# A change to a kernel

A Trainium2 kernel in raw Bass. Each change is traced through the code before it is run; then its result is given, and at the end why.

## The inputs

From the reference program:

~~~python
D_MODEL = 1024
BATCH = 1
SEQ = 512
DEPTH = 1
DEC_BATCH = 8
DEC_SEQ = 4
PAST_LEN = 2048
PAGE_SIZE = 128
POOL_WINDOWS = (2, 4, 8, 16)
N_POOL_GROUPS = len(POOL_WINDOWS)
POOL_GROUP = D_MODEL // 8
POOL_WIDTH = N_POOL_GROUPS * POOL_GROUP
POOL_BUF = max(POOL_WINDOWS) - 1
N_HEADS = 8
N_KV_HEADS = 2
HEAD_DIM = 64
GROUP = N_HEADS // N_KV_HEADS
Q_WIDTH = N_HEADS * HEAD_DIM
KV_WIDTH = N_KV_HEADS * HEAD_DIM
WINDOW = 128
ROPE_THETA = 10000.0
N_BRANCH = 2
IN_WIDTH = POOL_WIDTH + Q_WIDTH + 2 * KV_WIDTH + N_BRANCH * D_MODEL
D_FF = ((8 * D_MODEL // 3 + 127) // 128) * 128
ALPHA = (2.0 * DEPTH) ** 0.25
BETA = (8.0 * DEPTH) ** -0.25
LN_EPS = 1e-5
NEG_INF = -1e30
kernel_name = "hybrid_pool_swa_macaron_deepnorm_step"
_drawn_inputs = setup_inputs
def setup_inputs(seed: int = 0) -> dict:
    key = jax.random.key(seed)
    ks = jax.random.split(key, 32)
    f32 = jnp.float32
    wb = min(WINDOW, PAST_LEN)
    def nrm(k, shape, scale):
        return jax.random.normal(k, shape, f32) * scale
    L = DEPTH
    return {
        "x_prompt": nrm(ks[0], (BATCH, SEQ, D_MODEL), 1.0),
        "x_sample": nrm(ks[1], (DEC_BATCH, DEC_SEQ, D_MODEL), 1.0),
        "cache_pool_u": nrm(ks[2], (L, DEC_BATCH, POOL_BUF, POOL_WIDTH), 1.0),
        "cache_k_win": nrm(ks[3], (L, DEC_BATCH, wb, N_KV_HEADS, HEAD_DIM), 1.0),
        "cache_v_win": nrm(ks[4], (L, DEC_BATCH, wb, N_KV_HEADS, HEAD_DIM), 1.0),
        "w_in": nrm(ks[5], (L, D_MODEL, IN_WIDTH), D_MODEL ** -0.5),
        "pool_w_grp": nrm(ks[6], (L, N_POOL_GROUPS, POOL_GROUP, POOL_GROUP), POOL_GROUP ** -0.5),
        "pool_scale": 1.0 + nrm(ks[7], (L, POOL_WIDTH), 0.1),
        "attn_sinks": nrm(ks[8], (L, N_HEADS), 0.5),
        "w_pool_out": nrm(ks[9], (L, POOL_WIDTH, D_MODEL), POOL_WIDTH ** -0.5),
        "w_attn_out": nrm(ks[10], (L, Q_WIDTH, D_MODEL), Q_WIDTH ** -0.5),
        "w_out": nrm(ks[11], (L, D_MODEL, D_MODEL), BETA * D_MODEL ** -0.5),
        "ffn1_w1": nrm(ks[12], (L, D_MODEL, D_FF), D_MODEL ** -0.5),
        "ffn1_w3": nrm(ks[13], (L, D_MODEL, D_FF), D_MODEL ** -0.5),
        "ffn1_w2": nrm(ks[14], (L, D_FF, D_MODEL), BETA * D_FF ** -0.5),
        "ffn2_w1": nrm(ks[15], (L, D_MODEL, D_FF), D_MODEL ** -0.5),
        "ffn2_w3": nrm(ks[16], (L, D_MODEL, D_FF), D_MODEL ** -0.5),
        "ffn2_w2": nrm(ks[17], (L, D_FF, D_MODEL), BETA * D_FF ** -0.5),
        "ln1_g": 1.0 + nrm(ks[18], (L, D_MODEL), 0.02),
        "ln1_b": nrm(ks[19], (L, D_MODEL), 0.02),
        "ln2_g": 1.0 + nrm(ks[20], (L, D_MODEL), 0.02),
        "ln2_b": nrm(ks[21], (L, D_MODEL), 0.02),
        "ln3_g": 1.0 + nrm(ks[22], (L, D_MODEL), 0.02),
        "ln3_b": nrm(ks[23], (L, D_MODEL), 0.02),
    }
def setup_inputs(seed=0):
    import zlib
    import numpy as np
    out = dict(_drawn_inputs(seed))
    spreads = {}
    factors = {'attn_sinks': 48.981,
     'ln1_g': 2.865,
     'ln1_b': 2.783,
     'ln2_g': 7.78,
     'ln2_b': 16.409,
     'ln3_g': 22.589,
     'ln3_b': 23.235}
    for name, (base, spread) in spreads.items():
        noise = np.random.default_rng([zlib.crc32(name.encode()), seed]).standard_normal(out[name].shape)
        drawn = base * np.exp(spread * noise) if base else spread * noise
        out[name] = __import__('jax').numpy.asarray(drawn.astype(out[name].dtype))
    for name, factor in factors.items():
        out[name] = (out[name] * factor).astype(out[name].dtype)
    return out
~~~

## The kernel

This version passes the check below. Parts that the changes do not touch are left out, as marked.

~~~python
from contextlib import ExitStack
import numpy as np
import concourse.bass as bass
from concourse import mybir
P = 128
D = 1024
KD = D // P
SEQ = 512
DB, DS = 8, 4
NS = DB * DS
T = SEQ + NS
C = T // 2
# ... lines 13 to 17 left out
NG = len(WINDOWS)
BUF = 15
SEG = BUF + DS
LINE = BUF + SEQ + DB * SEG
H, KV, HD = 8, 2, 64
GQ = H // KV
WIN = 128
NBLK = SEQ // WIN
CTXK = DB * WIN
SKEYS = CTXK + NS
# ... lines 28 to 33 left out
SLOTS = 4
RAWS = 4
# ... lines 36 to 44 left out
F32 = mybir.dt.float32
F32R = mybir.dt.float32r
ALU = mybir.AluOpType
# ... lines 48 to 53 stand in the diff
          18: ["PV2"], 19: ["Sa"], 20.5: ["Sb"], 21: ["T3"], 22: ["PV3"], 24: ["Ta"], 25: ["Tb"], 27: ["PVs"]}
POOLED_AT = {7: (3, 2), 8: (1, 0)}
# ... lines 56 to 70 left out
def program(nc, a, out):
    ctx = ExitStack()
    with ctx:
        def sb(name, shape, dt=F32, where=None):
            return (where or ctx).enter_context(nc.sbuf_tensor(name, shape, dt))
        def sem(name):
            return ctx.enter_context(nc.semaphore(name))
        act_hi = sb("act_hi", [P, KD, T], F32R)
        act_lo = sb("act_lo", [P, KD, T], F32R)
        y = sb("y", [P, KD, T])
        ring_hi = sb("ring_hi", [P, SLOTS, KD, P], F32R)
        ring_lo = sb("ring_lo", [P, SLOTS, KD, P], F32R)
        raw = sb("raw", [P, RAWS, KD, P])
        band = sb("band", [P, 2 * WIN])
        smask = sb("smask", [P, SKEYS])
        ident = sb("ident", [P, P])
# ... lines 87 to 103 left out
        MAX, NEG_MAX, SINK, SUM, DEN, REC = range(6)
        with ExitStack() as ffn_mem:
# ... lines 106 to 108 left out
            with ExitStack() as x_mem:
                xin = sb("xin", [P, len(TOK_TILES), D], F32, x_mem)
# ... lines 111 to 142 left out
        uctx = p1[:, 0:POOLW]
        rows_u = p0[:, 0:2 * POOLW].rearrange("p (a n) -> p a n", a=2)
# ... lines 145 to 151 stand in the diff
        mixer_in = sem("mixer_in")
        hi_done = sem("hi_done")
        lo_done = sem("lo_done")
        mm_done = [sem(f"mm_done{c}") for c in range(2)]
# ... lines 156 to 173 left out
        aff_done = [sem(f"aff_done{c}") for c in range(2)]
        act_ready = [sem(f"act_ready{c}") for c in range(2)]
# ... lines 176 to 181 stand in the diff
        q_new_done = sem("q_new_done")
        z_done = sem("z_done")
# ... lines 184 to 192 left out
        side_stored = sem("side_stored")
        stored = sem("stored")
# ... lines 195 to 200 stand in the diff
                    return KD if (u - base) % (UP + DOWN) < UP else KF
            m = u - MIX_BASE
# ... lines 203 to 228 left out
        def _(sp):
            def w_tiles(w, k0, kn):
                return w[0, k0 * P:(k0 + kn) * P, :].rearrange("(k p) n -> p k n", p=P)
            def load(slot, src, kn, cols):
                first = kn // 2 if kn <= KD else KD
                sp.dma_start(raw[:, slot, 0:first, :], src[:, 0:first, cols]).then_inc(raw_in[slot], 16)
                dst = raw[:, slot, first:kn, :] if kn <= KD else ext_raw[:, slot, :, :]
                sp.dma_start(dst, src[:, first:kn, cols]).then_inc(raw_in[slot], 16)
            def raw_free(u):
                if not isinstance(u, int) or u >= RAWS:
                    sp.wait_ge(lo_done, u - (RAWS - 1))
            def ffn_loads(base, w1, w3, w2):
                w1k, w3k = w_tiles(w1, 0, KD), w_tiles(w3, 0, KD)
# ... lines 242 to 247 stand in the diff
                                 slice(c0 + n // 2 * P, c0 + (n // 2 + 1) * P))
                    with sp.Fori(1, (KF - 1) // 2) as i:
                        for n in range(4):
                            raw_free(i * 4 + (b + 2 + n))
                            load((b + 2 + n) % RAWS, (w1k, w3k)[n % 2], KD,
                                 bass.ds(i * (2 * P) + (c0 + (1 + n // 2) * P), P))
                    w2k = w_tiles(w2, half * KF, KF)
                    with sp.Fori(0, DOWN // 4) as o:
# ... lines 256 to 268 stand in the diff
            wo_k = w_tiles(a["w_out"], 0, KD)
            first_cols = [g * P for g in reversed(range(NG))] + [VOFF, KOFF]
            for m in range(MIX1):
# ... lines 272 to 275 left out
                if m < U_Q:
                    load(slot, win_k, KD, slice(first_cols[m], first_cols[m] + P))
                elif m < U_GA:
                    for kv in range(KV):
                        c0 = QOFF + kv * GQ * HD + (m - U_Q) * HD
                        sp.dma_start(raw[:, slot, :, kv * HD:(kv + 1) * HD],
                                     win_k[:, :, c0:c0 + HD]).then_inc(raw_in[slot], 16)
                elif not is_proj(m):
                    c0 = GOFF + (m >= U_GB) * D + o * P
                    load(slot, win_k, KD, slice(c0, c0 + P))
                elif m < U_GB:
                    load(slot, wpo_k, NG, slice(o * P, o * P + P))
                else:
                    for kv in range(KV):
                        src = a["w_attn_out"][0, kv * GQ * HD:(kv + 1) * GQ * HD, o * P:o * P + P]
                        sp.dma_start(raw[kv * HD:(kv + 1) * HD, slot, 0:GQ, :],
                                     src.rearrange("(j d) n -> d j n", d=HD)).then_inc(raw_in[slot], 16)
            for o in range(KD):
                raw_free(WO_BASE + o)
                load((WO_BASE + o) % RAWS, wo_k, KD, slice(o * P, o * P + P))
            ffn_loads(FFN2_BASE, a["ffn2_w1"], a["ffn2_w3"], a["ffn2_w2"])
            for i, (t0, n, _) in enumerate(TOK_TILES):
                sp.wait_ge(yout_done, i + 4)
                if i >= 3:
                    sp.wait_ge(yout_v_done, i - 2)
                dst = out["y_prompt"][0, t0:t0 + n, :] if t0 < SEQ else out["y_sample"].rearrange("b t d -> (b t) d")
                sp.dma_start(dst, xin[0:n, i, :]).then_inc(stored, 16)
            sp.wait_ge(stored, 16 * len(TOK_TILES))
# ... lines 304 to 310 stand in the diff
            pool.dma_start(p0[6 * KD:VEC_ROWS, 0:P], a["pool_scale"][0].rearrange("(g p) -> g p", p=P)) \
                .then_inc(vec_in, 16)
            loads = [(mean_w[:, :], a["c_mean"]), (band[:, :], a["c_band"]), (smask[:, :], a["c_smask"]),
                     (sinks[:, :], a["attn_sinks"][0:1, :].broadcast_to([P, H]))]
            for j in range(GQ):
                src = a["attn_sinks"][0:1, :].rearrange("a (k j) -> a j k", j=GQ)[:, j, :]
                loads.append((sinks_s[j * NS:(j + 1) * NS, :], src.broadcast_to([NS, KV])))
            assert len(loads) == CONST_DMAS
            for dst, src in loads:
                pool.dma_start(dst, src, allow_slow_non_contiguous=True).then_inc(consts_in, 16)
            def norm_sums(l, c, o):
                if 1 <= o < KD - 1:
# ... lines 323 to 325 left out
                    elif l:
# ... lines 327 to 329 left out
                    first = y[:, 0, tok(c)] if o == 1 else fsum[:, c, :]
                    pool.tensor_tensor(fsum[:, c, :], first, y[:, o, tok(c)], ALU.add).then_inc(fsum_done[c], 1)
# ... lines 332 to 341 left out
            pool.wait_ge(mm_done[0], UP)
            for name, src, n in (("k_win_sample", "cache_k_win", WIN), ("v_win_sample", "cache_v_win", WIN),
# ... lines 344 to 352 stand in the diff
            all_norm_sums(0)
            pool.wait_ge(mm_done[0], FFN_UNITS)
            pool.wait_ge(mm_done[1], FFN_UNITS)
# ... lines 356 to 367 left out
            for n, g in enumerate(reversed(range(NG))):
# ... lines 369 to 373 left out
                src = line[:, g, :]
                for i in range(g + 1):
# ... lines 376 to 379 left out
                    dst = wins[:, 2 + n if i == g else i % 2, :]
                    ins = pool.tensor_tensor(dst[:, lo:LINE], src[:, lo:LINE], src[:, lo - sh:LINE - sh], ALU.add)
                    ins.then_inc(win_done if i == g else win_step, 1)
                    steps += i < g
                    src = dst
# ... lines 385 to 401 left out
        def _(act):
            def split(u, kn, at=None):
                s, r = (u if at is None else at) % SLOTS, (u if at is None else at) % RAWS
                act.wait_ge(raw_in[r], u * (32 // RAWS) + (32 - r * (32 // RAWS)))
                if at is not None or u >= SLOTS:
                    act.wait_ge(mm_done[1], u - (SLOTS - 1))
                n = min(kn, KD)
                ins = act.activation(ring_hi[:, s, 0:n, :], raw[:, r, 0:n, :], ACT.Copy)
                if kn > KD:
                    ins = act.activation(ext_hi[:, s, :, :], ext_raw[:, r, :, :], ACT.Copy)
                ins.then_inc(hi_done, 1)
# ... lines 413 to 438 left out
            def through(u, c, func, at=None, scale=1.0):
                act.wait_ge(mm_done[c], u + 1)
# ... lines 441 to 443 left out
            def residual(u, c, n, scale):
                if n:
                    act.wait_ge(y_done[c], n)
                through(u, c, ACT.Copy, scale=scale)
            def ffn(l, base, y_n):
                for half in range(2):
                    b = base + half * (UP + DOWN)
                    def up_step(s, u, kn):
# ... lines 452 to 455 left out
                        if kn:
                            split(u + 2, kn, at=b + s + 2)
# ... lines 458 to 467 left out
                            up_step(2 + j, i * 4 + (b + 2 + j), KD)
                    for s in range(18, UP + LAG):
# ... lines 470 to 476 stand in the diff
                            residual(b + s, 0, y_n + s, 0.5)
                            if half == 1:
# ... lines 479 to 481 left out
                        if s >= LAG:
# ... lines 483 to 485 left out
                            if half == 1 and s == DOWN + 1:
                                norm_affine(l, 0)
# ... lines 488 to 510 stand in the diff
                bank = bank_of(u, c)
                if m < U_V:
                    act.wait_ge(mm_done[c], u + 1)
                    act.wait_ge(evac[c], u)
                    n = C if c == 0 else SEQ - C
                    ins = act.activation(line[:, NG - 1 - m, BUF + c * C:BUF + c * C + n], psum[:, bank, 0:n], ACT.Copy)
                    if c == 1:
                        seg = line[:, NG - 1 - m, BUF + SEQ:LINE].rearrange("p (b s) -> p b s", s=SEG)[:, :, BUF:SEG]
                        act.activation(seg, psum[:, bank, n:C].rearrange("p (b s) -> p b s", s=DS), ACT.Copy)
                        ins = act.activation(u_new[:, NG - 1 - m, :], psum[:, bank, n:C], ACT.Copy)
                    ins.then_inc(evac[c], 1)
                elif m == U_V:
                    act.wait_ge(mm_done[c], u + 1)
                    act.wait_ge(evac[c], u)
                    act.activation(vT[:, tok(c)], psum[:, bank, 0:C], ACT.Copy).then_inc(evac[c], 1)
                elif U_GA <= m < U_PA:
                    act.wait_ge(mm_done[c], u + 1)
                    act.wait_ge(evac[c], u)
                    act.activation(m1[:, m - U_GA, tok(c)], psum[:, bank, 0:C], ACT.Sigmoid).then_inc(evac[c], 1)
                elif m >= U_GB and not is_proj(m):
                    through(u, c, ACT.Sigmoid)
            def copy_out(dst, src):
                act.activation(dst, src, ACT.Copy).then_inc(att_free, 1)
# ... lines 534 to 586 left out
            for s in range(MIX1 + LAG):
# ... lines 588 to 594 left out
                if s >= LAG:
                    epilogue(s - LAG, 1)
                    split(MIX_BASE + s + 2, unit_kind(MIX_BASE + s + 2))
                beside(s)
            for s in range(KD + LAG):
# ... lines 600 to 604 left out
                if s >= LAG:
# ... lines 606 to 609 left out
                    for u in splits(WO_BASE, s, fourth=True):
                        split(u, unit_kind(u))
            ffn(2, FFN2_BASE, 3 * DOWN)
            norm_std(2, 1)
            for c in range(2):
# ... lines 615 to 621 stand in the diff
        @block.vector
        def _(dve):
            steps = [0]
            def step(ins):
                ins.then_inc(v_step, 1)
                steps[0] += 1
                dve.wait_ge(v_step, steps[0])
            def split(u, kn, at=None):
                s, r = (u if at is None else at) % SLOTS, (u if at is None else at) % RAWS
                dve.wait_ge(hi_done, u + 1)
                n = min(kn, KD)
                ins = dve.tensor_tensor(ring_lo[:, s, 0:n, :], raw[:, r, 0:n, :], ring_hi[:, s, 0:n, :], ALU.subtract)
                if kn > KD:
                    ins = dve.tensor_tensor(ext_lo[:, s, :, :], ext_raw[:, r, :, :], ext_hi[:, s, :, :], ALU.subtract)
                ins.then_inc(lo_done, 1)
            def hidden(u, c, n, f, at):
                dve.wait_ge(mm_done[c], u + 1)
# ... lines 639 to 644 left out
                hi = hid_hi[:, f, tok(c)] if isinstance(f, int) else hid_hi[:, bass.ds(f, 1), tok(c)]
                lo = hid_lo[:, f, tok(c)] if isinstance(f, int) else hid_lo[:, bass.ds(f, 1), tok(c)]
                v = tmp_v[:, c, :] if isinstance(f, int) else tmp_v[:, c:c + 1, :]
                dve.tensor_copy(hi, v).then_inc(hid_hi_done[c], 1)
                dve.wait_ge(hid_hi_done[c], n + 1)
                dve.tensor_tensor(lo, v, hi, ALU.subtract).then_inc(hid_done[c], 1)
# ... lines 651 to 671 left out
            def norm_center(l, c):
                dve.wait_ge(stats_done[c], l + 1)
                bank = stat_bank(l, c)
# ... lines 675 to 679 left out
                dve.tensor_tensor(s, psum[:, bank ^ 1, 0:C], s, ALU.subtract).then_inc(var_done[c], 1)
                for half in halves:
                    ins = dve.tensor_tensor(half, half, mean, ALU.subtract)
                ins.then_inc(center_done[c], 1)
# ... lines 684 to 686 left out
            def norm_scale(l, c):
                dve.wait_ge(center_done[c], l + 1)
                dve.wait_ge(rec_done[c], l + 1)
                if l == 2:
                    r = stat[:, c:c + 1, :].broadcast_to([P, 2, C])
                    for i in range(KD // 2):
                        pair = y[:, 2 * i:2 * i + 2, tok(c)]
                        dve.tensor_tensor(pair, pair, r, ALU.mult).then_inc(norm_done[c], 1)
                    return
                for o in range(KD + 2):
                    if o < KD:
                        dve.scalar_tensor_tensor(out=y[:, o, tok(c)], in0=y[:, o, tok(c)],
                                                 scalar=ln_gb[:, 2 * l, o:o + 1], in1=stat[:, c, :],
                                                 op0=ALU.mult, op1=ALU.mult).then_inc(norm_done[c], 1)
                    if o >= 2:
                        k = o - 2
                        dve.wait_ge(aff_done[c], KD * l + k + 1)
# ... lines 704 to 716 stand in the diff
                    def up_step(s, u, n, kn, f=None):
                        f = s // 2 if f is None else f
# ... lines 719 to 722 left out
                        if kn:
                            split(u + 2, kn, at=b + s + 2)
                    if l == 2 and half == 0:
                        norm_center(1, 1)
                        split(b + 3, KD)
# ... lines 728 to 738 left out
                    for s in range(DOWN + LAG):
# ... lines 740 to 747 left out
                        if s >= LAG:
# ... lines 749 to 752 left out
                                norm_reciprocal(l, 0)
                            if half == 1 and s == DOWN + 1:
# ... lines 755 to 764 stand in the diff
                dve.wait_ge(evac[c], u)
                dve.wait_ge(evac[1 - c], u - LAG if c == 0 else u + LAG + 1)
                x = psum[:, bank_of(u, c), 0:C]
                step(dve.tensor_tensor(tmp_v[:, c, :], x, cos_sin[:, 0, tok(c)], ALU.mult))
                half = HD // 2
                for q in range(0, P, half):
                    to = q + half if q % HD == 0 else q - half
                    ins = dve.tensor_tensor(tmp_r[to:to + half], x[q:q + half, :],
                                            cos_sin[q:q + half, 1, tok(c)], ALU.mult)
                step(ins)
                dve.tensor_tensor(dst, tmp_v[:, c, :], tmp_r, ALU.add).then_inc(evac[c], 1)
            def epilogue(m, c):
                u = MIX_BASE + m
                if m == U_K:
                    rotate(u, c, kT[:, tok(c)])
                elif U_Q <= m < U_GA:
                    rotate(u, c, qT[:, m - U_Q, tok(c)])
# ... lines 782 to 785 left out
                elif is_proj(m):
                    dve.wait_ge(mm_done[c], u + 1)
# ... lines 788 to 803 left out
            def pooled(g):
# ... lines 805 to 815 left out
                dve.scalar_tensor_tensor(out=line[:, g, tail], in0=total[:, tail], scalar=1.0 / WINDOWS[g],
                                         in1=line[:, g, tail], op0=ALU.mult, op1=ALU.subtract).then_inc(z_done, 1)
# ... lines 818 to 857 left out
            def divide(i):
# ... lines 859 to 870 left out
                ins.then_inc(prob_done, 1)
            def attended(name):
                dve.wait_ge(att_mm, written(name))
                if name == "PVs":
                    t0, n = SEQ, NS
                else:
                    t0, n = int(name[2]) * WIN, WIN
# ... lines 878 to 893 left out
            for s in range(MIX1 + LAG):
# ... lines 895 to 902 left out
                if s >= LAG:
                    epilogue(s - LAG, 1)
                    split(MIX_BASE + s + 2, unit_kind(MIX_BASE + s + 2))
                beside(s)
            for s in range(KD + LAG):
# ... lines 908 to 914 left out
                if s >= LAG:
# ... lines 916 to 921 left out
                    for u in splits(WO_BASE, s):
                        split(u, unit_kind(u))
# ... lines 924 to 926 left out
            norm_scale(2, 1)
            for o in range(LAST_AFFINE, KD):
# ... lines 929 to 935 stand in the diff
        def _(pe):
            def weights(s, k, hi):
                if k < KD:
                    return (ring_hi if hi else ring_lo)[:, s, k, :]
                return (ext_hi if hi else ext_lo)[:, s, k - KD, :]
            def part(u, c, kn, x_hi, x_lo, at=None, ready=None):
# ... lines 942 to 948 stand in the diff
                    if ready:
                        ready(k)
                    o = psum[:, bank, 0:C]
                    pe.matmul(o, weights(s, k, True), x_hi[:, k, tok(c)], start=k == 0, stop=False)
# ... lines 953 to 960 stand in the diff
                pe.matmul(psum[:, stat_bank(l, c), 0:C], mean_w[:, 0:P], fsum[:, c, :], start=True, stop=True) \
                    .then_inc(shift_mm[c], 1)
            def stats(l, c):
                bank = stat_bank(l, c)
                pe.wait_ge(shift_done[c], l + 1)
                pe.wait_ge(fsum_done[c], (KD - 2) * (l + 1))
                pe.matmul(psum[:, bank, 0:C], mean_w[:, 0:P], fsum[:, c, :], start=True, stop=False)
                pe.wait_ge(sqsum_done[c], (KD - 2) * (l + 1))
                pe.matmul(psum[:, bank ^ 1, 0:C], mean_w[:, 0:P], sq[:, 4 * c, :], start=True, stop=False)
                pe.wait_ge(y_done[c], y_before(l) + KD)
                pe.matmul(psum[:, bank, 0:C], mean_w[:, 0:P], y[:, KD - 1, tok(c)], start=False, stop=True)
                pe.wait_ge(sq_done[c], sq_op(l, KD - 1))
                pe.matmul(psum[:, bank ^ 1, 0:C], mean_w[:, 0:P], sq[:, sq_slot(c, KD - 1), :], start=False,
                          stop=True).then_inc(stats_done[c], 1)
            def ffn(l, base, act_l, hid_n):
                for half in range(2):
# ... lines 977 to 993 stand in the diff
                            s = LAG + 4 + j
                            part(i * 4 + (b + s), 0, KD, act_hi, act_lo, at=b + s)
                            part(i * 4 + (b + s - LAG), 1, KD, act_hi, act_lo, at=b + s - LAG)
# ... lines 997 to 999 left out
                    if l == 0 and half == 0:
                        pe.wait_ge(vec_in, 16 * VEC_DMAS)
                        pe.wait_ge(evac[0], b - 2)
                        pe.transpose(psum[:, VEC_BANK, 0:VEC_ROWS], vec_rows, ident[0:VEC_ROWS, 0:VEC_ROWS]) \
                            .then_inc(turn_done, 1)
                    def hid_wait(c):
                        return lambda k: pe.wait_ge(hid_done[c], hid_n + k + 1)
                    for s in range(DOWN + LAG):
                        if l == 0 and half == 0 and s == 1:
                            pe.wait_ge(vecs_done, 1)
                        if s < DOWN:
                            part(b + s, 0, KF, hid_hi, hid_lo, ready=hid_wait(0) if s == 0 else None)
                        if half == 1 and s == 2:
                            shift(l, 0)
                        if s >= LAG:
                            part(b + s - LAG, 1, KF, hid_hi, hid_lo, ready=hid_wait(1) if s == LAG else None)
                        if half == 1 and s == 2 + LAG:
                            shift(l, 1)
                        if half == 1 and s == DOWN - 1:
# ... lines 1019 to 1032 stand in the diff
                    for b in range(2):
                        pe.wait_ge(evac[b], UNITS)
                else:
                    pe.wait_ge(yout_done, 6)
                for o in range(KD):
# ... lines 1038 to 1041 left out
                    for i, (t0, n, _) in list(enumerate(TOK_TILES))[3 * c:3 * c + 3]:
                        ins = pe.transpose(psum[0:n, out_bank(i) + o // 4, (o % 4) * P:(o % 4 + 1) * P],
                                           y[:, o, t0:t0 + n], ident[:, :])
# ... lines 1045 to 1052 stand in the diff
                    pe.wait_ge(var_done[1], 1)
                elif name != ROUNDS[0]:
                    pe.wait_ge(att_free, freed_before(name))
                if name == "poolctx":
                    pe.wait_ge(evac[1], FFN_UNITS)
                    pe.wait_ge(mixer_in, 16 * MIXER_DMAS)
                    for g in range(NG):
                        ins = pe.transpose(psum[:, 4, g * P:g * P + DB * BUF], uctx[0:DB * BUF, g * P:(g + 1) * P],
                                           ident[0:DB * BUF, 0:DB * BUF])
                elif name == "kctx":
                    for b in range(DB):
                        ins = pe.transpose(psum[:, 5 + b // 4, (b % 4) * P:(b % 4 + 1) * P], kctx[b // 4][:, b % 4, :],
                                           ident[:, :])
                elif name == "uout":
                    for c in range(2):
                        pe.wait_ge(evac[c], MIX_BASE + NG)
                    for g in range(NG):
                        pe.transpose(psum[0:BUF, 4, g * P:(g + 1) * P], line[:, g, SEQ:SEQ + BUF], ident[:, :])
                        ins = pe.transpose(psum[0:NS, 5, g * P:(g + 1) * P], u_new[:, g, :], ident[:, :])
                elif name == "vkout":
# ... lines 1073 to 1078 left out
                    ins = pe.transpose(psum[0:NS, 7, 0:P], kT[:, SEQ:T], ident[:, :])
                elif name in GROUPS:
                    for i, g in enumerate(GROUPS[name]):
# ... lines 1082 to 1088 left out
                        ins = pe.matmul(psum[:, 5 + 2 * i, n:C], w, seg, start=True, stop=True)
                elif name in ("Sa", "Sb"):
# ... lines 1091 to 1093 left out
                    for kv, h in enumerate(heads):
                        ins = pe.matmul(psum[:, 4 + kv, :], q_new[h, :], kctxT[h, 512 * half:512 * half + 512],
                                        start=True, stop=True)
                    for kv, h in enumerate(heads) if half else ():
                        ins = pe.matmul(psum[:, 6 + kv, 0:NS], q_new[h, :], kT[h, SEQ:T], start=True, stop=True)
                elif name[0] == "S":
# ... lines 1100 to 1104 left out
                    for j in range(GQ):
                        at = (j % 2) * 2 * WIN
                        for kv in range(KV):
                            h = slice(kv * HD, (kv + 1) * HD)
                            ins = pe.matmul(psum[:, 4 + 2 * kv + j // 2, at + k0:at + 2 * WIN],
# ... lines 1110 to 1126 left out
                elif name == "PVs":
# ... lines 1128 to 1132 left out
                    for kv, h in enumerate(heads):
                        k0 = kv * (DB + 1) * P + CTXK
                        ins = pe.matmul(psum[h, 4, 0:P], vN[0:NS, NBLK, h], pT[0:NS, k0:k0 + P], start=False, stop=True)
                else:
                    n = int(name[2])
                    first = 1 if n == 0 else 0
                    for kt in range(first, 2):
                        for kv in range(KV):
                            h = slice(kv * HD, (kv + 1) * HD)
                            ins = pe.matmul(psum[h, 4, :], vN[:, n - 1 + kt, h],
                                            pT[:, (2 * kt + kv) * 512:(2 * kt + kv + 1) * 512], start=kt == first,
                                            stop=kt == 1)
                ins.then_inc(att_mm, 1)
            def mix_part(m, c):
                u = MIX_BASE + m
                if not is_proj(m):
                    part(u, c, KD, act_hi, act_lo, ready=act_wait(1, c) if m == 0 else None)
# ... lines 1150 to 1167 left out
            for s in range(KD + LAG):
                def m_wait(c):
                    return lambda k: pe.wait_ge(m_done[c], k + 1)
                if s < KD:
                    part(WO_BASE + s, 0, KD, m_hi, m_lo, ready=m_wait(0) if s == 0 else None)
                if s == 2:
                    shift(1, 0)
                if s >= LAG:
                    part(WO_BASE + s - LAG, 1, KD, m_hi, m_lo, ready=m_wait(1) if s == LAG else None)
# ... lines 1177 to 1180 left out
            stats(1, 1)
            ffn(2, FFN2_BASE, 2, 2 * KF)
# ... lines 1183 to 1190 stand in the diff
MIXER_DMAS = 7
VEC_DMAS = 7
VEC_ROWS = 6 * KD + NG
SIDE_STORES = 3 + 1 + DB + 2 + 2 * DB
def constants():
# ... lines 1196 to 1210 left out
    mean = np.concatenate([np.full((P, P), 1.0 / D), np.full((P, 1), EPS)], axis=1).astype(f)
    return {"c_ident": np.eye(P, dtype=f), "c_mean": mean, "c_cos_sin": cos_sin,
# ... lines 1213 to 1231 left out
~~~

## The check

Each version is built for the chip and then run in the instruction-level simulator with its race detector on. The run must end, and the outputs must be finite and agree with the reference within bounds. A version can fail by a data race, a semaphore race, a deadlock, NaN or inf, wrong values, a read of memory that it has not written, or a refusal by the build. The simulator fills memory that was never written with NaN and refuses most reads of bytes that still belong to an earlier tile.

## Change 1, to the kernel above

~~~diff
--- before.py
+++ after.py
@@ -48,6 +48,8 @@
 ACT = mybir.ActivationFunctionType
 AX = mybir.AxisListType
 U_V, U_K, U_Q, U_GA, U_PA, U_GB = 4, 5, 6, 10, 18, 26
+TURNS = [(0, 0), (1, 0), (2, None), (0, 1), (1, 1), (5, None), (3, 0), (3, 1), (4, 0), (4, 1)]
+TURNS0 = 5
 TOK_TILES = [(0, 128, 0), (128, 128, 0), (256, 16, 0), (272, 128, 1), (400, 112, 1), (512, 32, 1)]
 STAGES = {1: ["poolctx"], 1.5: ["kctx"], 6: ["uout"], 8: ["vkout"], 9: ["grp0"], 10: ["grp1"], 10.5: ["S0"],
           11.5: ["S1"], 13: ["T0"], 14: ["S2"], 14.5: ["PV0"], 15: ["T1"], 16: ["S3"], 16.5: ["PV1"], 17: ["T2"],
@@ -145,7 +147,10 @@
         psum = ctx.enter_context(nc.psum_tensor("psum", [P, 8, 512], F32))
         ident_in = sem("ident_in")
         consts_in = sem("consts_in")
-        x_in = [sem(f"x_in{i}") for i in range(len(TOK_TILES))]
+        x_in = [sem(f"x_in{i}") for i in range(len(TURNS))]
+        first_in = sem("first_in")
+        first_hi = sem("first_hi")
+        first_lo = sem("first_lo")
         raw_in = [sem(f"raw_in{i}") for i in range(RAWS)]
         vec_in = sem("vec_in")
         vecs_done = sem("vecs_done")
@@ -176,6 +181,7 @@
         turn_done = sem("turn_done")
         turn_read = sem("turn_read")
         in_hi_done = sem("in_hi_done")
+        in_lo_done = sem("in_lo_done")
         v_step = sem("v_step")
         win_step = sem("win_step")
         win_done = sem("win_done")
@@ -195,6 +201,13 @@
         block = ctx.enter_context(nc.Block())
         def tok(c):
             return slice(c * C, c * C + C)
+        def turn_view(j):
+            i, h = TURNS[j]
+            t0, n, _ = TOK_TILES[i]
+            k = slice(0, KD) if h is None else slice(h * KD // 2, (h + 1) * KD // 2)
+            bank = 3 if h is None else 4 + 2 * (i % 3) + h
+            o = k.stop - k.start
+            return (k, slice(t0, t0 + n), psum[:, bank, 0:o * n].rearrange("p (o t) -> p o t", o=o))
         def unit_kind(u):
             for base in (0, FFN2_BASE):
                 if base <= u < base + FFN_UNITS:
@@ -242,6 +255,9 @@
                 for half in range(2):
                     b, c0 = base + half * (UP + DOWN), half * KF * P
                     for n in range(6):
+                        if b + n == 3:
+                            for j in range(TURNS0, len(TURNS)):
+                                load_x(j)
                         if b + n:
                             raw_free(b + n)
                             load((b + n) % RAWS, (w1k, w3k)[n % 2], KD,
@@ -256,13 +272,21 @@
                         for n in range(4):
                             raw_free(o * 4 + (b + UP + n))
                             load((b + UP + n) % RAWS, w2k, KF, bass.ds(o * (4 * P) + n * P, P))
-            for i, (t0, n, _) in enumerate(TOK_TILES):
+            def load_x(j):
+                i, h = TURNS[j]
+                t0, n, _ = TOK_TILES[i]
+                cols = slice(0, D) if h is None else slice(h * D // 2, (h + 1) * D // 2)
                 src = a["x_prompt"][0, t0:t0 + n, :] if t0 < SEQ else a["x_sample"].rearrange("b t d -> (b t) d")
-                sp.dma_start(xin[0:n, i, :], src).then_inc(x_in[i], 16)
-                if i == 0:
-                    sp.dma_start(ident[:, :], a["c_ident"]).then_inc(ident_in, 16)
-                if i == 2:
-                    load(0, w_tiles(a["ffn1_w1"], 0, KD), KD, slice(0, P))
+                sp.dma_start(xin[0:n, i, cols], src[:, cols]).then_inc(x_in[j], 16)
+            first_w = w_tiles(a["ffn1_w1"], 0, KD)
+            sp.dma_start(ident[:, :], a["c_ident"]).then_inc(ident_in, 16)
+            for j in range(3):
+                load_x(j)
+            sp.dma_start(raw[:, 0, 0:KD // 2, :], first_w[:, 0:KD // 2, 0:P]).then_inc(first_in, 16)
+            for j in range(3, TURNS0):
+                load_x(j)
+            for k in (KD // 2, 3 * KD // 4):
+                sp.dma_start(raw[:, 0, k:k + KD // 4, :], first_w[:, k:k + KD // 4, 0:P]).then_inc(raw_in[0], 16)
             ffn_loads(0, a["ffn1_w1"], a["ffn1_w3"], a["ffn1_w2"])
             win_k = w_tiles(a["w_in"], 0, KD)
             wpo_k = w_tiles(a["w_pool_out"], 0, NG)
@@ -304,7 +328,7 @@
             sp.wait_ge(side_stored, 16 * SIDE_STORES)
         @block.gpsimd
         def _(pool):
-            pool.wait_ge(x_in[-1], 16)
+            pool.wait_ge(mm_done[0], 2)
             for i, name in enumerate(("ln1_g", "ln1_b", "ln2_g", "ln2_b", "ln3_g", "ln3_b")):
                 pool.dma_start(p0[i * KD:(i + 1) * KD, 0:P], a[name][0].rearrange("(k p) -> k p", p=P)) \
                     .then_inc(vec_in, 16)
@@ -344,9 +368,9 @@
                                  ("pool_u_sample", "cache_pool_u", BUF)):
                 pool.dma_start(out[name][0, :, 0:n - DS], a[src][0, :, DS:n]).then_inc(side_stored, 16)
             def add_bias(l):
-                pool.wait_ge(act_ready[1], KD * (l + 2))
+                pool.wait_ge(act_ready[1], KD * (l + 1))
                 for c in range(2):
-                    pool.wait_ge(act_ready[c], KD * (l + 2))
+                    pool.wait_ge(act_ready[c], KD * (l + 1))
                     for o in range(KD):
                         pool.tensor_scalar(y[:, o, tok(c)], y[:, o, tok(c)], ln_gb[:, 2 * l + 1, o:o + 1], None,
                                            ALU.add).then_inc(biased[c], 1)
@@ -470,7 +494,7 @@
                         up_step(s, b + s, unit_kind(b + s + 2))
                     b += UP
                     if l == 0 and half == 0:
-                        act.wait_ge(turn_done, len(TOK_TILES) + 1)
+                        act.wait_ge(turn_done, len(TURNS) + 1)
                         act.activation(vecs[:, :], psum[:, VEC_BANK, 0:VEC_ROWS], ACT.Copy).then_inc(vecs_done, 1)
                     for s in range(DOWN + LAG):
                         if s < DOWN:
@@ -488,23 +512,36 @@
                             for u in splits(b, s, fourth=True):
                                 split(u, unit_kind(u))
                     y_n += DOWN
-            for i, (t0, n, _) in enumerate(TOK_TILES):
-                act.wait_ge(turn_done, i + 1)
-                for h in range(2):
-                    ins = act.activation(y[:, 4 * h:4 * h + 4, t0:t0 + n],
-                                         psum[:, in_bank(i) + h, 0:4 * n].rearrange("p (o t) -> p o t", o=4), ACT.Copy)
-                ins.then_inc(turn_read, 1)
-                if i in (2, 5):
-                    act.wait_ge(turn_read, i + 1)
-                    for k in range(KD // 2):
-                        pair = slice(2 * k, 2 * k + 2)
-                        act.activation(act_hi[:, pair, tok(i // 3)], y[:, pair, tok(i // 3)], ACT.Copy) \
-                            .then_inc(in_hi_done, 1)
-                        if k == 0:
-                            split(3 * (i // 3), KD)
-                if i == 2:
-                    split(1, KD)
-                    split(2, KD)
+            def first_split(k):
+                act.activation(ring_hi[:, 0, k:k + KD // 2, :], raw[:, 0, k:k + KD // 2, :], ACT.Copy) \
+                    .then_inc(first_hi if k == 0 else hi_done, 1)
+            def turned(j):
+                k, t, src = turn_view(j)
+                act.wait_ge(turn_done, j + 1)
+                act.activation(act_hi[:, k, t], src, ACT.Copy).then_inc(in_hi_done, 1)
+            def keep(j):
+                k, t, src = turn_view(j)
+                act.wait_ge(in_lo_done, j + 1)
+                act.activation(y[:, k, t], src, ACT.Copy).then_inc(turn_read, 1)
+            for j in range(3):
+                turned(j)
+            act.wait_ge(first_in, 16)
+            first_split(0)
+            for j in range(3, TURNS0):
+                turned(j)
+            act.wait_ge(raw_in[0], 32)
+            first_split(KD // 2)
+            split(1, KD)
+            for j in range(TURNS0):
+                keep(j)
+            split(2, KD)
+            turned(TURNS0)
+            split(3, KD)
+            keep(TURNS0)
+            for j in range(TURNS0 + 1, len(TURNS)):
+                turned(j)
+            for j in range(TURNS0 + 1, len(TURNS)):
+                keep(j)
             ffn(0, 0, 0)
             def epilogue(m, c):
                 u = MIX_BASE + m
@@ -615,7 +652,7 @@
                 if c:
                     norm_affine(2, 1)
                 for h in range(2 - c):
-                    act.wait_ge(turn_done, len(TOK_TILES) + 2 + 2 * c + h)
+                    act.wait_ge(turn_done, len(TURNS) + 2 + 2 * c + h)
                     for i, (t0, n, _) in list(enumerate(TOK_TILES))[3 * c:3 * c + 3]:
                         act.activation(xin[0:n, i, 512 * h:512 * h + 512], psum[0:n, out_bank(i) + h, :], ACT.Copy) \
                             .then_inc(yout_done, 1)
@@ -704,13 +741,14 @@
                         dve.scalar_tensor_tensor(out=act_lo[:, k, tok(c)], in0=y[:, k, tok(c)],
                                                  scalar=ln_gb[:, 2 * l + 1, k:k + 1], in1=act_hi[:, k, tok(c)],
                                                  op0=ALU.add, op1=ALU.subtract).then_inc(act_ready[c], 1)
-            def split_act(c):
-                for i in range(KD // 2):
-                    dve.wait_ge(in_hi_done, KD // 2 * c + i + 1)
-                    hi, v = act_hi[:, 2 * i:2 * i + 2, tok(c)], y[:, 2 * i:2 * i + 2, tok(c)]
-                    dve.tensor_tensor(act_lo[:, 2 * i:2 * i + 2, tok(c)], v, hi, ALU.subtract).then_inc(act_ready[c], 2)
-                    if i == 0:
-                        split(3 * c, KD)
+            def turned(j):
+                k, t, src = turn_view(j)
+                dve.wait_ge(in_hi_done, j + 1)
+                dve.tensor_tensor(act_lo[:, k, t], src, act_hi[:, k, t], ALU.subtract).then_inc(in_lo_done, 1)
+            def first_split(k):
+                dve.tensor_tensor(ring_lo[:, 0, k:k + KD // 2, :], raw[:, 0, k:k + KD // 2, :],
+                                  ring_hi[:, 0, k:k + KD // 2, :], ALU.subtract) \
+                    .then_inc(first_lo if k == 0 else lo_done, 1)
             def ffn(l, base, hid_n):
                 for half in range(2):
                     b = base + half * (UP + DOWN)
@@ -755,10 +793,20 @@
                                 norm_scale(l, 0)
                             for u in splits(b, s):
                                 split(u, unit_kind(u))
-            split_act(0)
+            for j in range(3):
+                turned(j)
+            dve.wait_ge(first_hi, 1)
+            first_split(0)
+            for j in range(3, TURNS0):
+                turned(j)
+            dve.wait_ge(hi_done, 1)
+            first_split(KD // 2)
             split(1, KD)
             split(2, KD)
-            split_act(1)
+            turned(TURNS0)
+            split(3, KD)
+            for j in range(TURNS0 + 1, len(TURNS)):
+                turned(j)
             ffn(0, 0, 0)
             def rotate(u, c, dst):
                 dve.wait_ge(mm_done[c], u + 1)
@@ -929,7 +977,7 @@
                 dve.wait_ge(norm_done[1], 2 * KD + o // 2 + 1)
                 dve.tensor_scalar(y[:, o, tok(1)], y[:, o, tok(1)], ln_gb[:, 4, o:o + 1], ln_gb[:, 5, o:o + 1],
                                   ALU.mult, ALU.add).then_inc(aff_v_done, 1)
-            dve.wait_ge(turn_done, len(TOK_TILES) + 5)
+            dve.wait_ge(turn_done, len(TURNS) + 5)
             for i, (t0, n, _) in list(enumerate(TOK_TILES))[3:6]:
                 dve.tensor_copy(xin[0:n, i, 512:1024], psum[0:n, out_bank(i) + 1, :]).then_inc(yout_v_done, 1)
         @block.tensor
@@ -942,7 +990,8 @@
                 s = (u if at is None else at) % SLOTS
                 banks = ring_of(u if at is None else at)
                 bank = bank_of(u if at is None else at, c)
-                pe.wait_ge(lo_done, u + 1)
+                if ready != first_ready:
+                    pe.wait_ge(lo_done, u + 1)
                 if at is not None or u >= banks:
                     pe.wait_ge(evac[c], u - (banks - 1))
                 for k in range(kn):
@@ -953,8 +1002,15 @@
                     pe.matmul(o, weights(s, k, True), x_lo[:, k, tok(c)], start=False, stop=False)
                     ins = pe.matmul(o, weights(s, k, False), x_hi[:, k, tok(c)], start=False, stop=k == kn - 1)
                 ins.then_inc(mm_done[c], 1)
+            def first_ready(k):
+                if k == 0:
+                    pe.wait_ge(first_lo, 1)
+                    pe.wait_ge(in_lo_done, 3)
+                if k == KD // 2:
+                    pe.wait_ge(lo_done, 1)
+                    pe.wait_ge(in_lo_done, TURNS0)
             def act_wait(l, c):
-                return lambda k: pe.wait_ge(act_ready[c], KD * l + k + 1)
+                return lambda k: pe.wait_ge(act_ready[c], KD * (l - 1) + k + 1)
             def shift(l, c):
                 pe.wait_ge(fsum_done[c], (KD - 2) * l + 1)
                 pe.wait_ge(consts_in, 16 * CONST_DMAS)
@@ -977,17 +1033,27 @@
                     b = base + half * (UP + DOWN)
                     fresh = half == 0
                     def up_static(s, c):
-                        part(b + s, c, KD, act_hi, act_lo, ready=act_wait(act_l, c) if fresh and s == 0 else None)
+                        if s or not fresh:
+                            ready = None
+                        elif l:
+                            ready = act_wait(act_l, c)
+                        else:
+                            ready = None if c else first_ready
+                        part(b + s, c, KD, act_hi, act_lo, ready=ready)
                     if l == 2 and half == 0:
                         pe.wait_ge(evac[1], b - 1)
                     up_static(0, 0)
-                    if l == 0 and half == 0:
-                        for i in range(3, len(TOK_TILES)):
-                            turn_in(i)
                     up_static(1, 0)
-                    if l == 0 and half == 0:
-                        pe.wait_ge(turn_read, len(TOK_TILES))
                     for s, c in ((2, 0), (3, 0), (0, 1), (1, 1), (4, 0), (2, 1), (5, 0), (3, 1)):
+                        if l == 0 and half == 0 and (s, c) == (3, 0):
+                            pe.wait_ge(turn_read, TURNS0)
+                            for j in range(TURNS0, len(TURNS)):
+                                turn_in(j)
+                            pe.wait_ge(turn_read, TURNS0 + 1)
+                            pe.wait_ge(in_lo_done, TURNS0 + 1)
+                        if l == 0 and half == 0 and (s, c) == (0, 1):
+                            pe.wait_ge(turn_read, len(TURNS))
+                            pe.wait_ge(in_lo_done, len(TURNS))
                         up_static(s, c)
                     with pe.Fori(0, 4) as i:
                         for j in range(4):
@@ -1019,14 +1085,13 @@
                             stats(l, 0)
                     hid_n += KF
                 stats(l, 1)
-            def turn_in(i):
-                t0, n, _ = TOK_TILES[i]
-                pe.wait_ge(x_in[i], 16)
-                if i >= 3:
-                    pe.wait_ge(turn_read, i - 2)
-                for o in range(KD):
-                    ins = pe.transpose(psum[:, in_bank(i) + o // 4, (o % 4) * n:(o % 4 + 1) * n],
-                                       xin[0:n, i, o * P:(o + 1) * P], ident[0:n, 0:n])
+            def turn_in(j):
+                i = TURNS[j][0]
+                k, t, dst = turn_view(j)
+                pe.wait_ge(x_in[j], 16)
+                for o in range(k.start, k.stop):
+                    ins = pe.transpose(dst[:, o - k.start, :], xin[0:t.stop - t.start, i, o * P:(o + 1) * P],
+                                       ident[0:t.stop - t.start, 0:t.stop - t.start])
                 ins.then_inc(turn_done, 1)
             def turn_out(c):
                 if c == 0:
@@ -1045,8 +1110,8 @@
                     if o % 4 == 3:
                         ins.then_inc(turn_done, 1)
             pe.wait_ge(ident_in, 16)
-            for i in range(3):
-                turn_in(i)
+            for j in range(TURNS0):
+                turn_in(j)
             ffn(0, 0, 0, 0)
             def attend(name):
                 if name == "kctx":
@@ -1183,8 +1248,6 @@
             turn_out(0)
             turn_out(1)
 VEC_BANK = (UP + 1) % 4
-def in_bank(i):
-    return 2 + 2 * (i % 3)
 def out_bank(i):
     return 2 * (i % 3)
 CONST_DMAS = 4 + GQ
~~~

### Trace

1. Diff in order.
- `TURNS` gives ten transpose jobs, with `TURNS0 = 5`.
- Semaphores: ten `x_in`; new `first_in`, `first_hi`, `first_lo`, `in_lo_done`.
- `turn_view` maps job to k range, tokens and PSUM bank.
- SP: x loads are cut into halves, jobs 5..9 issue before unit 3's load, and raw slot 0 comes in three DMAs.
- Pool: the first wait becomes `mm_done[0] >= 2`; `add_bias` thresholds drop by KD.
- ACT: `turned`, `keep`, `first_split`; `turn_done` offsets use `len(TURNS)`.
- DVE: `split_act` goes; `turned` and `first_split` arrive.
- PE: `part` skips `lo_done` under `first_ready`; `act_wait` drops by KD; `turn_in` moves. `in_bank` goes.

2. Coverage and banks. Jobs 0..4 take banks 4, 6, 3, 5, 7, all distinct. Jobs 5..9 take 3, 4, 5, 6, 7. Widths are 4*128 = 512, 8*16 = 128 (job 2), 8*32 = 256 (job 5) and 4*112 = 448 (tile 4), each within one 512-word bank. Jobs 0..4 cover tokens 0..271, k 0..7; jobs 5..9 cover 272..543. Nothing is missed or doubled.

3. `bank_of` is left out. `VEC_BANK = (UP + 1) % 4` with UP = 22 gives 3, guarded by `evac[0], b - 2`, so unit 19 is the last user of that bank. That fits c = 0 on banks u % 4, and the placement of the new waits fits c = 1 on 4 + u % 4.

4. Does the second transpose batch overwrite a bank still being read? PE runs units 0, 1, 2 for c = 0 in banks 0..2, then `pe.wait_ge(turn_read, TURNS0)`. `turn_read` comes from `keep(j)`, which itself waits `in_lo_done, j + 1`. Thus ACT's two reads and DVE's read of jobs 0..4 are complete. Closed by that pair.

5. Does unit 3 or the c = 1 work meet a transpose bank? Before (3, 0), `turn_read >= 6` covers job 5 in bank 3. Before (0, 1), `turn_read` and `in_lo_done` must reach 10, covering banks 4..7. The vector transpose into bank 3 comes much later.

6. Can ACT and DVE read one bank together? For job j, ACT's copy increments `in_hi_done`, DVE waits j + 1, and `keep(j)` waits DVE's increment. ACT meanwhile works on other jobs. In the first batch those are other banks; ACT's `turned(5)` on bank 3 needs `turn_done` 6, hence `turn_read` 5, hence DVE finished job 2. The skill's PSUM page counts simultaneous reads from two engines on a bank as a collision; these chains prevent it.

7. First matmul inputs. At k = 0, PE waits `first_lo` 1 and `in_lo_done` 3: jobs 0, 1, 2 supply k 0..3 of tokens 0..271. At k = 4 it waits `lo_done` 1 and `in_lo_done` 5: jobs 3 and 4 supply k 4..7. ACT's first half waits `first_in` 16; the second waits `raw_in[0]` 32, two DMAs of 16 each. `ring_hi` half 0 precedes `first_lo` through `first_hi`. Every byte is written before it is read.

8. Later weight counts. Second-half splits increment `hi_done` and `lo_done` to 1, and split(1), (2), (3) carry them to 2, 3, 4. Unit 4's load waits `lo_done` 1, issued by DVE after the first half; the skill says VectorE's queue is strict FIFO, and ACT's reads of both halves were awaited by DVE. `raw_in[0]` for unit 4 needs 4*8+32 = 64, which its load's 32 more gives.

9. Deadlock? ACT: turned 0..2, first half, turned 3..4, second half, split(1), keep 0..4, split(2), turned(5). DVE: turned 0..2, first half, turned 3..4, second half, split(1), split(2), turned(5), split(3). PE's unit 2 needs `lo_done` 3, which both engines supply before waiting for job 5. PE then transposes 5..9 without awaiting `hi_done` 4. ACT does split(3), then keep(5), whose `in_lo_done` 6 comes from DVE before its split(3). PE's wait for `turn_read` 6 is met. DVE turned 6..9 follows ACT turned 6..9, then keep 6..9 raises the count to 10. SP issues x jobs 5..9 after unit 2's load and with no wait before them. No cycle.

10. Is the x reload condition repeated? `b + n == 3` holds only for b = 0; the next half has b = UP + DOWN = 30, and FFN2 is higher. `load_x` is bound before `ffn_loads(0, ...)` runs.

11. Who orders `y` now that ACT's own `turn_read` wait is gone? `y` is not an input to making `act_hi` or `act_lo`; both read PSUM. Later users follow matmuls: PE waited `turn_read` 10 before c = 1 unit 0, and every down unit comes after that, so `mm_done` carries the order to ACT and DVE. Closed.

12. `act_ready` lost its first KD increments. The mixer's `act_wait(1, c)` becomes k + 1; FFN2's `act_wait(2, c)` becomes 8 + k + 1; `add_bias(0)` needs 8. `norm_scale` yields 8 for l = 0 and 16 by l = 1. All agree. Any `act_ready` wait inside unprinted lines cannot be tested.

13. `turn_done`: ten jobs plus the vector transpose give 11; outputs raise it to 12, 13, 14, 15. ACT waits 12, 13, 14 and DVE waits 15. Each matches.

14. Memory sharing with `xin`. Allocations after `x_mem` are left out. If hidden buffers share it, DVE enters `ffn` only after `turned(9)`, so `turn_done` is at least 10 and all input transposes have finished reading. ACT also enters after them. Pool's old wait on only the last x load did not order transposes, so `p0` and the constants had no protection against overlap with `xin` from it; that gives no sign the removed wait protected memory. `mm_done[0]` reaches 2 without needing Pool.

15. Legality: ACT reads fp32 PSUM into F32R SBUF; DVE's subtraction has one PSUM tensor, within the skill's limit of one. Shapes are [128, 4, n] or [128, 8, n] on each side. Half-row x DMAs keep contiguous columns. Eight added semaphores are a small growth.

16. `part` compares `ready != first_ready`; None and the lambdas differ, so only unit 0 for c = 0 skips `lo_done`, and it waits at k = 4 instead. Unit 0 for c = 1 gets None and keeps the `lo_done` wait.

17. Weighing: no fault is found. The riskiest new access is PE rewriting banks 3..7 for jobs 5..9, closed by `pe.wait_ge(turn_read, TURNS0)` together with `keep`'s `in_lo_done` wait. Residual doubt lies in unprinted waits and allocations. The forecast is a pass.

Verdict before the run: it passes the check (chance of passing: 87 in 100).

### Result

The version passed the check. It also gave the right result on a Trainium2 chip.

## Why change 1 passed

A near version failed with a data race:

~~~text
PsumBankConflict: PSUM bank conflict (core 0): Activation READ(psum) and the earlier DVE READ(psum) both use PSUM bank 4, partitions 0-31, and nothing orders them: the earlier instruction is DVE instruction #1 and engine Activation is only synchronized with DVE instructions through #0.
Prior Instruction I-2549 : DVE TensorTensor wait:S[in_hi_done]>=1 out=[dt.float32r@act_lo_set:[[4352, 128], [544, 4], [1, 128]]] in=[dt.float32@psum_set+2048:[[4096, 128], [1, 512]], dt.float32r@act_hi_set:[[4352, 128], [544, 4], [1, 128]]] op=AluOpType.subtract  update:S[in_lo_done]++1
[cut]
~~~

From that version to this one:

~~~diff
--- before.py
+++ after.py
@@ -522,4 +522,5 @@
             def keep(j):
                 k, t, src = turn_view(j)
+                act.wait_ge(in_lo_done, j + 1)
                 act.activation(y[:, k, t], src, ACT.Copy).then_inc(turn_read, 1)
             for j in range(3):
@@ -536,6 +537,6 @@
             split(2, KD)
             turned(TURNS0)
+            split(3, KD)
             keep(TURNS0)
-            split(3, KD)
             for j in range(TURNS0 + 1, len(TURNS)):
                 turned(j)
~~~

The place most easily broken is double reading of the transposes' PSUM banks. For job 0, ACT's `turned` reads bank 4. DVE's `turned` then reads it again for `act_lo`, and ACT's `keep` reads it a third time into `y`. The first two are ordered by `dve.wait_ge(in_hi_done, j + 1)`, the last two by `act.wait_ge(in_lo_done, j + 1)`.

The near version lacked that second wait. Its message shows DVE's subtract with `wait:S[in_hi_done]>=1`, reading `psum_set+2048` (4 * 512, bank 4) and updating `in_lo_done`: this is job 0. The Activation read is likely `keep(0)`, as the message does not print it. Before it, ACT waits only on `turn_done`, `first_in` and `raw_in`, none of which reports job 0's DVE read.

The rule is that two engines reading one bank in the same quadrant must be ordered. It comes from the message and from the Trainium skill's PSUM page, which counts read against read as a collision. Moving `split(3, KD)` does not supply that order.

PE's reuse of banks 3 to 7 is held by `pe.wait_ge(turn_read, TURNS0)` and by the earlier `in_lo_done` waits in `first_ready`. Before (3, 0) and (0, 1), PE waits for 6 and then 10 on both counters.

The trace in hindsight. Step 6 decided it: it follows `in_hi_done`, then `in_lo_done`, and names simultaneous reads as a collision, which is what the near run reported.

One slip, in step 1: "x loads are cut into halves". Four of the six tiles are cut; jobs 2 and 5 load tiles 2 and 5 whole. Step 2's widths of 128 and 256 already use the true layout.

Steps 3, 12 and 14 rest partly on left-out lines: `bank_of`, possible further `act_ready` waits, and what shares memory with `xin`. The simulator pass settles those for the check. The correct result on the chip is a separate observation.

To carry over. When a change makes two engines read the same PSUM bank in turn, trace a wait for each handover, including the return to the first engine for its second read: read against read also collides.
